# A change to a kernel

A Trainium2 kernel in raw Bass. Each change is traced through the code before it is run; then its result is given, and at the end why.

## The inputs

From the reference program:

~~~python
D_MODEL = 1024
BATCH = 1
SEQ = 512
DEPTH = 2
DEC_BATCH = 8
DEC_SEQ = 1
PAST_LEN = 4096
PAGE_SIZE = 128
N_META = 16
N_MIXERS = 2
N_RET_LAYERS = (DEPTH + 1) // 2
N_CONV_LAYERS = DEPTH // 2
RET_HEADS = 4
RET_DK = D_MODEL // RET_HEADS
RET_DV = 2 * RET_DK
RET_VDIM = RET_HEADS * RET_DV
RET_IN = 2 * D_MODEL + 2 * RET_VDIM
RET_CHUNK = 128
ROPE_BASE = 10000.0
CONV_DIM = D_MODEL
CONV_WIDTH = 3
D_FF = 2816
FFN_CONV_WIDTH = 3
NORM_EPS = 1e-6
GN_EPS = 1e-6
kernel_name = "retnet_shortconv_convffn_decoder_step"
_drawn_inputs = setup_inputs
def setup_inputs(seed: int = 0) -> dict:
    key = jax.random.key(seed)
    ks = jax.random.split(key, 20)
    nrm = jax.random.normal
    f32 = jnp.float32
    return {
        "x_prompt": nrm(ks[0], (BATCH, SEQ, D_MODEL), f32),
        "x_sample": nrm(ks[1], (DEC_BATCH, DEC_SEQ, D_MODEL), f32),
        "state_ret": 0.05 * nrm(ks[2], (N_RET_LAYERS, DEC_BATCH, RET_HEADS, RET_DK, RET_DV), f32),
        "state_conv": nrm(ks[3], (N_CONV_LAYERS, DEC_BATCH, CONV_WIDTH - 1, CONV_DIM), f32),
        "state_ffn": nrm(ks[4], (DEPTH, DEC_BATCH, FFN_CONV_WIDTH - 1, D_FF), f32),
        "meta_tokens": nrm(ks[5], (N_META, D_MODEL), f32),
        "norm_mix": 1.0 + 0.05 * nrm(ks[6], (DEPTH, D_MODEL), f32),
        "norm_ffn": 1.0 + 0.05 * nrm(ks[7], (DEPTH, D_MODEL), f32),
        "norm_final": 1.0 + 0.05 * nrm(ks[8], (D_MODEL,), f32),
        "w_ret_in": nrm(ks[9], (N_RET_LAYERS, D_MODEL, RET_IN), f32) * D_MODEL ** -0.5,
        "w_ret_out": nrm(ks[10], (N_RET_LAYERS, RET_VDIM, D_MODEL), f32) * RET_VDIM ** -0.5,
        "w_sc_in": nrm(ks[11], (N_CONV_LAYERS, D_MODEL, 3 * CONV_DIM), f32) * D_MODEL ** -0.5,
        "w_sc_conv": nrm(ks[12], (N_CONV_LAYERS, CONV_WIDTH, CONV_DIM), f32) * CONV_WIDTH ** -0.5,
        "w_sc_out": nrm(ks[13], (N_CONV_LAYERS, CONV_DIM, D_MODEL), f32) * CONV_DIM ** -0.5,
        "w_ffn_in": nrm(ks[14], (DEPTH, D_MODEL, 2 * D_FF), f32) * D_MODEL ** -0.5,
        "w_ffn_conv": nrm(ks[15], (DEPTH, FFN_CONV_WIDTH, D_FF), f32) * FFN_CONV_WIDTH ** -0.5,
        "b_ffn_conv": 0.02 * nrm(ks[16], (DEPTH, D_FF), f32),
        "w_ffn_out": nrm(ks[17], (DEPTH, D_FF, D_MODEL), f32) * D_FF ** -0.5,
    }
def setup_inputs(seed=0):
    import zlib
    import numpy as np
    out = dict(_drawn_inputs(seed))
    spreads = {}
    factors = {'b_ffn_conv': 3.849}
    for name, (base, spread) in spreads.items():
        noise = np.random.default_rng([zlib.crc32(name.encode()), seed]).standard_normal(out[name].shape)
        drawn = base * np.exp(spread * noise) if base else spread * noise
        out[name] = __import__('jax').numpy.asarray(drawn.astype(out[name].dtype))
    for name, factor in factors.items():
        out[name] = (out[name] * factor).astype(out[name].dtype)
    return out
~~~

## The kernel

This version passes the check below. Parts that the changes do not touch are left out, as marked.

~~~python
from contextlib import ExitStack
import numpy as np
import concourse.bass as bass
from concourse import mybir
F32 = mybir.dt.float32
F32R = mybir.dt.float32r
ACT = mybir.ActivationFunctionType
ALU = mybir.AluOpType
P = 128
D = 1024
KD = D // P
N_META, SEQ, NB = 16, 512, 8
TP = N_META + SEQ
T = TP + NB
HEADS, DK, DV = 4, 256, 512
VDIM = HEADS * DV
DFF = 2816
JF = DFF // P
PAST = 4096
EPS = 1e-6
BLK = [(128 * j, min(128, TP - 128 * j)) for j in range(5)]
PCOL = [0, 536, 936, 1208, 1352]
PTOT = 1376
CUT = 256
TILE = 32
C_RET = 8
N_RET = T - C_RET
N_SC = T - 12
UNIT = 1024
NR, NS = 2, 4
U_HEAD = 16
U_FFN_IN = [HEADS * U_HEAD, HEADS * U_HEAD + 44 + 22 + 24 + 8]
U_FFN_OUT = [u + 44 for u in U_FFN_IN]
U_SC_IN = U_FFN_OUT[0] + 22
U_SC_OUT = U_SC_IN + 24
U_ALL = U_FFN_OUT[1] + 22
X_SETUP = 0
PAIR_A, PAIR_B = (1, 2), (0, 3)
PAIRS = (PAIR_A, PAIR_B)
INNER = (1, 2, 3, 1)
DOWN = PAIR_A + PAIR_B
XW_RET = X_SETUP + 8 * HEADS
XW_FFN = [XW_RET + 8, XW_RET + 24]
XW_SC = XW_RET + 16
N_CONST = 9
PR_ZERO = N_CONST + 2
K_LAG = 2
Z_AT = (2, 4, 7, 8)
SEED = 3
FF_CONV, FF_BIAS, FF_ROWS = 32, 38, 40
D_MIX, D_FFN, D_FINAL, D_CONV, D_STATE, D_ROWS = 0, 2, 4, 5, 8, 24
def build(nc, io):
    ctx = ExitStack()
    def sem(name):
        return ctx.enter_context(nc.semaphore(name))
    def sb(name, shape, dt=F32, scope=ctx):
        return scope.enter_context(nc.sbuf_tensor(name, shape, dt))
    with ctx:
        X = sb("x_res", [P, KD, T])
        with ExitStack() as s0:
            YT = sb("y_t", [P, KD, 520], scope=s0)
        HH = sb("h_hi", [P, KD * T + P], F32R)
        HL = sb("h_lo", [P, KD * T + P], F32R)
        RAW = sb("w_raw", [P, NR, UNIT])
        WH = sb("w_hi", [P, NS, UNIT], F32R)
        WL = sb("w_lo", [P, NS, UNIT], F32R)
        TMP = sb("tmp", [P, 5, T])
        R = sb("rms", [P, T])
        RN = sb("rms_rows", [P, 5])
        CF = sb("ffn_consts", [P, JF, FF_ROWS])
        CD = sb("model_consts", [P, KD, D_ROWS])
        GF = [sb(f"ffn_last{l}", [P, 10, JF]) for l in range(2)]
        GC = sb("conv_last", [P, 10, KD])
        IDENT = sb("ident", [P, P])
        MEAN_D = sb("mean_d", [P, P])
        MEAN_V = sb("mean_v", [P, P])
        EPST = sb("eps", [P, 1])
        HT = sb("h_tail", [P, KD, TILE])
        SEEDT = sb("seed", [P, 8])
        SEL = sb("row_sum", [P, NB])
        KV = TMP[:].rearrange("p a n -> p (a n)")[:, 2 * T:2 * T + 2 * DV]
        VT = TMP[:, 4, 0:P]
        PS = ctx.enter_context(nc.psum_tensor("ps", [P, 8, 512], F32))
        VSCR = nc.dram_tensor("v_scratch", (NB, DV), F32, kind="Internal").ap()
        with ExitStack() as s1:
            SQ = sb("x_squares", [P, KD, T], scope=s1)
        with ExitStack() as s2:
            with ExitStack() as s3:
                VB = sb("v_bcast", [P, NB, DV], scope=s3)
            ZRH = sb("ret_z_hi", [P, 4, N_RET], F32R, scope=s2)
            ZRL = sb("ret_z_lo", [P, 4, N_RET], F32R, scope=s2)
            S = sb("states", [P, NB, 2 * DV], scope=s2)
            O = sb("q_k_or_out", [P, 4, T], scope=s2)
            Q, K = O[:, 0:2, :], O[:, 2:4, :]
            V = sb("v_rows", [P, 5, DV], scope=s2)
            KN = sb("k_rows", [P, 5, DK], scope=s2)
            G = sb("gate", [P, 4 * N_RET], scope=s2)
            PR = sb("scores", [P, PTOT], scope=s2)
            OS = sb("dec_out_rows", [P, DV], scope=s2)
            QG = sb("dec_q", [P, 2, NB], scope=s2)
            QM = sb("dec_q_spread", [P, 2, 96], scope=s2)
            KD8 = sb("dec_k", [P, 2, NB], scope=s2)
            DEC = sb("decay", [P, TP + 6 + 24], scope=s2)
            COS = sb("cos_r", [P, T], scope=s2)
            SIN = sb("sin_r", [P, T], scope=s2)
        with ExitStack() as s4:
            ZH = sb("z_hi", [P, JF, N_SC], F32R, scope=s4)
            ZL = sb("z_lo", [P, JF, N_SC], F32R, scope=s4)
        with ExitStack() as s5:
            YN = sb("y_rows", [P, 4, D], scope=s5)
            YS = sb("y_samples", [P, KD, NB], scope=s5)
        const_in, ffn_in, tab_in = sem("const_in"), sem("ffn_in"), sem("tab_in")
        x_in = [sem(f"x_in{k}") for k in range(KD)]
# ... lines 114 to 128 left out
        stat_done, rows_stat = sem("stat_done"), sem("rows_stat")
        score_done, knat_done, kv_done = sem("score_done"), sem("knat_done"), sem("kv_done")
        inner_done, samp_done, ot_done = sem("inner_done"), sem("samp_done"), sem("ot_done")
        gstat_done, gate2_done = sem("gstat_done"), sem("gate2_done")
        y_t = sem("y_t_done")
        down_done = sem("down_done")
        hi_ready = sem("hi_ready")
        h_hi, h_sq, rstd, rows_rstd = sem("h_hi_ready"), sem("h_sq"), sem("rstd"), sem("rows_rstd")
        v_ready, kn_ready, kv_ready = sem("v_ready"), sem("kn_ready"), sem("kv_ready")
        samp_kv, o_ready, os_ready = sem("samp_kv"), sem("o_ready"), sem("os_ready")
        o_sq, g_std, g_silu, z_hi = sem("o_sq"), sem("g_std"), sem("g_silu"), sem("ret_z_hi_ready")
        conv_some, ff_silu, ff_hi = sem("conv_some"), sem("ff_silu"), sem("ff_hi")
        end_act, warm, y_ready = sem("end_act"), sem("warm"), sem("y_ready")
        lo_ready = sem("lo_ready")
        x_written, prep_step, cr_ready = sem("x_written"), sem("prep_step"), sem("cos_r_ready")
        h_lo, ss_sum, r_ready, rn_ready = sem("h_lo_ready"), sem("ss_sum"), sem("r_ready"), sem("rn_ready")
# ... lines 145 to 147 left out
        up_read = sem("up_read")
        conv_sum, gate_read, ff_mul, ff_lo = sem("conv_sum"), sem("gate_read"), sem("ff_mul"), sem("ff_lo")
        sc_read, sc_step = sem("sc_read"), sem("sc_step")
        y_out, ys_out, ys_sent = sem("y_out"), sem("ys_out"), sem("ys_sent")
        v_some, sel_ready = sem("v_some"), sem("sel_ready")
        gf_kept, gc_kept = sem("gf_kept"), sem("gc_kept")
        def spans(w):
            w0 = w + (-w) % 4
            at = 0 if w0 == w else 512 - w0
            return ((0, at, w0), (1, 0, 2 * w - w0))
        def halves(ap, a=2):
            if a == 2 and spans(ap.shape[-1] // 2)[0][1]:
                return ap
            return ap.rearrange("p (a n) -> p a n", a=a)
        def slot(s, w):
            at = spans(w)[0][1]
            if at:
                return PS[:].rearrange("p b n -> p (b n)")[:, 1024 * s + at:1024 * s + at + 2 * w]
            return PS[:, 2 * s:2 * s + 2, 0:w]
        def h_cols(t, k, c, n):
            return t[:, k * T + c:k * T + c + n]
# ... lines 169 to 171 left out
        def _(pool):
            pool.memset(IDENT[:], 0.0).then_inc(const_ready, 1)
            pool.memset(MEAN_D[:], 1.0 / D).then_inc(const_ready, 1)
            pool.memset(MEAN_V[:], 1.0 / DV).then_inc(const_ready, 1)
            pool.memset(EPST[:], EPS).then_inc(const_ready, 1)
            pool.memset(HH[:, KD * T:].bitcast(F32), 0.0).then_inc(const_ready, 1)
            pool.memset(HL[:, KD * T:].bitcast(F32), 0.0).then_inc(const_ready, 1)
            pool.memset(HT[:], 0.0).then_inc(const_ready, 1)
            pool.memset(TMP[:, 3, 0:NB], 0.0).then_inc(const_ready, 1)
            pool.wait_ge(const_ready, 1)
            pool.affine_select(out=IDENT[:], in_=IDENT[:], compare_op=ALU.not_equal, fill=1.0, base=0,
                               pattern=[[-1, P]], channel_multiplier=1).then_inc(const_ready, 1)
            pool.memset(SEEDT[:, 0:1], 0.0).then_inc(unit_done, NS)
            pool.memset(SEEDT[:, 1:2], 0.0).then_inc(hi_ready, NR)
            pool.memset(SEEDT[:, 2:3], 0.0).then_inc(lo_ready, NR)
            pool.memset(SEEDT[:, 3:4], 0.0).then_inc(up_read, SEED)
            pool.memset(SEEDT[:, 4:5], 0.0).then_inc(sc_read, SEED)
            pool.memset(QM[:], 0.0).then_inc(const_ready, 1)
            pool.memset(PR[:, TP:T], 0.0).then_inc(const_ready, 1)
            pool.wait_ge(ys_out, 1)
            pool.dma_start(io["y_sample"], YS[:].rearrange("p k b -> p (k b)")).then_inc(ys_sent, 16)
        @block.sync
        def _(sp):
# ... lines 195 to 202 left out
            def in_heads(h, n):
                if 6 <= n <= 9:
                    sp.wait_ge(tail_read, 4 * h + (n - 5))
                load(n, U_HEAD, h)
            def x_tile(k):
                sp.dma_start(X[:, k, :], io["x_all"][:, k, :]).then_inc(x_in[k], 16)
            st_in = io["state_ret"][0].rearrange("b h (i e) v -> b h i (e v)", e=2)
            st_out = io["ret_s"][0].rearrange("b h (i e) v -> b h i (e v)", e=2)
            kv_dst = io["ret_p"][0, 0].rearrange("h (i e) v -> h i (e v)", e=2)
            sp.dma_start(RAW[:, 0, 0:512], w_all[0, :, 0:512]).then_inc(half_in, 16)
            x_tile(0)
            sp.dma_start(CD[:], io["model_consts"]).then_inc(const_in, 16)
            sp.dma_start(RAW[:, 0, 512:], w_all[0, :, 512:]).then_inc(raw_in[0], 16)
            x_tile(1)
            in_heads(0, 1)
            x_tile(2)
            x_tile(3)
            in_heads(0, 2)
            x_tile(4)
# ... lines 222 to 227 left out
            def head(h, first):
# ... lines 229 to 238 left out
                    sp.dma_start(S[:, b, :], st_in[b, h]).then_inc(s_in[b], 16)
                    if b == 3:
                        in_heads(h, 6)
                for n in range(7, 14):
                    in_heads(h, n)
                sp.wait_ge(v_tail, 4 * h + 4)
                sp.dma_start(VSCR, V[16:24, 4, :]).then_inc(v_sent, 16)
                sp.wait_ge(v_sent, 16 * h + 16)
                for half in range(2):
                    b = half * NB // 2
                    sp.dma_start(VB[:, b:b + NB // 2, :], VSCR[b:b + NB // 2, :].partition_broadcast(P)).then_inc(vb_in[half], 16)
                sp.wait_ge(kv_ready, h + 1)
                sp.dma_start(kv_dst[h], KV).then_inc(kv_sent, 16)
                for b in range(NB):
                    sp.wait_ge(s_upd, NB * h + (b + 1))
# ... lines 254 to 261 left out
            def ffn_units(l):
                with sp.Fori(0, JF // 2) as i:
                    for n in range(4):
                        load(U_FFN_IN[l] + n, 4, i)
                for n in range(22):
                    load(U_FFN_OUT[l] + n)
                    if n == 4:
                        sp.wait_ge(gf_kept, JF * (l + 1))
                        sp.dma_start(io["ffn_last"][l], GF[l][:].rearrange("p t j -> p (t j)")).then_inc(sent, 16)
# ... lines 271 to 276 left out
            sp.wait_ge(gc_kept, KD)
            sp.dma_start(io["conv_last"], GC[:].rearrange("p t j -> p (t j)")).then_inc(sent, 16)
            ffn_units(1)
            for b in range(4):
                sp.wait_ge(y_out, b + 1)
                sp.wait_ge(end_act, b + 1)
                sp.dma_start(io["y_prompt"][0, P * b:P * (b + 1), :], YN[:, b, :]).then_inc(sent, 16)
            sp.wait_ge(copied, 48)
            sp.wait_ge(sent, 16 * (4 + 2 + 1))
            sp.wait_ge(ys_sent, 16)
        @block.tensor
        def _(pe):
            mm = pe.matmul
            def three(s, w, lhs, xh, xl, first, last):
                wh, wl = lhs
                for n, (a, b) in enumerate(((wh, xh), (wh, xl), (wl, xh))):
                    lo = 0
                    for half, at, n_col in spans(w):
                        out = mm(PS[:, 2 * s + half, at:at + n_col], a, b[:, lo:lo + n_col],
                                 start=first and n == 0, stop=last and n == 2)
                        lo += n_col
                return out
            def unit_ready(c, m=0, i=0):
                pe.wait_ge(lo_ready, m * i + (NR + c + 1))
            def lhs_pair(c, kk, e):
                lo = kk * 256 + e * P
                return WH[:, c % NS, lo:lo + P], WL[:, c % NS, lo:lo + P]
# ... lines 304 to 534 left out
            def ffn(l, norm):
                c0, n_in = (8, 528) if l == 0 else (12, 524)
                w, wo = n_in // 2, (n_in - 4) // 2
                u0 = U_FFN_IN[l]
                x_all = XW_RET if l == 0 else XW_SC
                def body(i, first):
                    if first:
                        pe.wait_ge(x_written, x_all - 2)
                        pair_of_k(c0, PAIR_A, u0, w, h_ready=8 * norm, between=lambda: norm_statistic(norm, x_all, n_in))
                        pe.wait_ge(rstd, norm + 1)
                    else:
                        pe.wait_ge(up_read, 2 * i + (JF * l + SEED))
                        pair_of_k(c0, PAIR_A, u0, w, 4, i)
                        pe.wait_ge(gate_read, 2 * i + JF * l)
                    pair_of_k(c0 + 4, PAIR_B, u0 + 2, wo, 4, i)
                body(0, True)
                with pe.Fori(1, JF // 2) as i:
                    body(i, False)
                for n in range(22):
                    g, v = divmod(n, 11)
                    c = U_FFN_OUT[l] + n
                    unit_ready(c)
                    order = [(kk, t) for kk in range(2) for t in range(4)]
                    if v == 10:
                        order = [(kk, t) for t in range(4) for kk in range(2)]
                    for kk, t in order:
                        j = 2 * v + kk
                        if g == 0 and t == 0:
                            pe.wait_ge(ff_lo, JF * l + 8 * l + j + 1)
                        if j == 0:
                            if g == 1:
                                pe.wait_ge(x_written, XW_FFN[l] - 8 + t + 1)
                            elif t == 0:
                                pe.wait_ge(up_read, JF * (l + 1) + SEED)
                            elif t >= 2:
                                pe.wait_ge(gate_read, JF * (l + 1) + t - 3)
                        at = kk * 512 + t * P
                        out = three(DOWN[t], wo, (WH[:, c % NS, at:at + P], WL[:, c % NS, at:at + P]),
                                    ZH[:, j, 0:2 * wo], ZL[:, j, 0:2 * wo], j == 0, j == JF - 1)
                        if v == 10 and kk == 1 and t < 3:
                            out.then_inc(down_done, 1)
                    out.then_inc(unit_done, 1)
            ffn(0, 1)
            w = N_SC // 2
            def sc_body(i, first):
                for pair in range(2):
                    for which in range(3):
                        slots = PAIRS[(pair + which) % 2]
                        n = pair * 6 + which * 2
                        if first and n == 0:
                            pe.wait_ge(x_written, XW_FFN[0] - 2)
                            pair_of_k(12, slots, U_SC_IN, w, h_ready=16,
                                      between=lambda: norm_statistic(2, XW_FFN[0], N_SC))
                            pe.wait_ge(rstd, 3)
                        else:
                            if not (first and n == 2):
                                pe.wait_ge(sc_read, 12 * i + (n - 2 + SEED))
                            pair_of_k(12, slots, U_SC_IN + n, w, 12, i)
# ... lines 593 to 610 left out
                        out = three(slots[e], w, lhs_pair(c, kk, e), ZH[:, k, :], ZL[:, k, :], k == 0, k == KD - 1)
                out.then_inc(unit_done, 1)
            ffn(1, 3)
            def y_rows(bank, b, half):
                n = P if b < 4 else NB
                for k in range(4 * half, 4 * half + 4):
                    if b == 0:
                        pe.wait_ge(y_ready, k + 1)
                    out = pe.transpose(PS[0:n, bank, (k % 4) * P:(k % 4 + 1) * P], YT[:, k, b * P:b * P + n], IDENT[:])
                out.then_inc(y_t, 1)
            pe.wait_ge(x_written, XW_FFN[1] - 2)
            for b in range(4):
                y_rows(2 + b, b, 0)
            pe.wait_ge(x_written, XW_FFN[1])
            def y_statistic(tile, first):
                for b in range(4):
                    mm(PS[:, 7, b:b + 1], TMP[:, tile, b * P:b * P + P], MEAN_D[:, 0:1], start=first and b == 0, stop=False)
                return mm(PS[:, 7, 8:16], MEAN_D[:], TMP[:, tile, SEQ:SEQ + NB], start=False, stop=not first)
            pe.wait_ge(ss_sum, 34)
            y_statistic(2, True)
            pe.wait_ge(h_sq, 40)
            y_statistic(1, False).then_inc(rows_stat, 1)
            for b in range(3):
                y_rows((0, 1, 6)[b], b, 1)
            pe.wait_ge(rows_rstd, 4)
            y_rows(7, 3, 1)
        @block.scalar
        def _(act):
            fn = act.activation
            def split_hi(c, m=0, i=0):
                act.wait_ge(unit_done, m * i + (c + 1))
                rounds = c // NR + 1
                act.wait_ge(raw_in[c % NR], (16 * m // NR) * i + 16 * rounds)
                fn(WH[:, c % NS, :], RAW[:, c % NR, :], ACT.Copy).then_inc(hi_ready, 1)
            def norm_tile(k, norm, c, n, g):
                if g is not None:
                    fn(h_cols(HH, k, c, n), X[:, k, c:c + n], ACT.Copy, scale=CD[:, k, g:g + 1]).then_inc(h_hi, 1)
                elif k < KD - 1:
                    fn(YT[:, k, :], X[:, k, c:c + n], ACT.Copy, scale=CD[:, k, D_FINAL:D_FINAL + 1]).then_inc(y_ready, 1)
                if k >= 2:
                    act.wait_ge(ss_sum, 7 * norm + k - 1)
                fn(TMP[:, k % 2, 0:n], X[:, k, c:c + n], ACT.Square).then_inc(h_sq, 1)
                if g is None and k == KD - 1:
                    fn(YT[:, k, :], X[:, k, c:c + n], ACT.Copy, scale=CD[:, k, D_FINAL:D_FINAL + 1]).then_inc(y_ready, 1)
            def root(s, w, dst, done):
                fn(dst, slot(s, w), ACT.Sqrt, bias=EPST[:]).then_inc(done, 1)
            act.wait_ge(const_ready, N_CONST)
            fn(SEEDT[:, 7:8], EPST[:], ACT.Square).then_inc(warm, 1)
# ... lines 659 to 661 left out
            def square_x(k):
                fn(SQ[:, k, :], X[:, k, :], ACT.Square).then_inc(h_sq, 1)
# ... lines 664 to 682 left out
            def head(h, first, last):
# ... lines 684 to 702 left out
                def outer(b):
                    if b in (0, NB // 2):
                        act.wait_ge(vb_in[b // (NB // 2)], 16 * h + 16)
                    if b >= 2:
                        act.wait_ge(s_upd, 8 * h + (b - 1))
                    for e in range(2):
                        at = (b % 2) * 1024 + e * DV
                        fn(G[:, at:at + DV], VB[:, b, :], ACT.Copy, scale=KD8[:, e, b:b + 1]).then_inc(samp_kv, 1)
                outer(0)
                outer(1)
                act.wait_ge(kv_done, h + 1)
                fn(KV, PS[:, 6:8, :].rearrange("p e v -> p (e v)"), ACT.Copy).then_inc(kv_ready, 1)
                act.wait_ge(samp_done, h + 1)
                fn(OS[:], PS[:, 1, :], ACT.Copy).then_inc(os_ready, 1)
                for dt in range(4):
                    outer(dt + 2)
                    act.wait_ge(inner_done, 4 * h + (dt + 1))
                    at = 1024 * INNER[dt] + CUT
# ... lines 721 to 761 left out
            def ffn(l, norm_no):
                c0, n_in = (8, 528) if l == 0 else (12, 524)
                n_out, u0 = n_in - 4, U_FFN_IN[l]
                def body(i, first):
                    split_hi(u0 + NS, 4, i)
                    if first:
                        act.wait_ge(stat_done, norm_no + 1)
                        root(3, n_in // 2, halves(R[:, c0:]), rstd)
                    split_hi(u0 + 1 + NS, 4, i)
                    for t in range(2):
                        act.wait_ge(up_read, 2 * i + (JF * l + SEED + t + 1))
                        j = 2 * i + t
                        fn(TMP[:, 2 + t, 0:n_out - NB], TMP[:, t, 2:n_out - 6], ACT.Identity,
                           bias=CF[:, bass.ds(j, 1), FF_BIAS + l], scale=CF[:, bass.ds(j, 1), FF_CONV + 3 * l]).then_inc(conv_some, 1)
                        fn(TMP[:, 2 + t, n_out - NB:n_out], CF[:, bass.ds(j, 1), 16 * l:16 * l + NB].rearrange("p o b -> p (o b)"),
                           ACT.Copy).then_inc(conv_some, 1)
                    split_hi(u0 + 2 + NS, 4, i)
                    for t in range(2):
                        act.wait_ge(conv_sum, 4 * i + (2 * JF * l + 3 + t))
                        fn(TMP[:, 2 + t, 0:n_out], TMP[:, 2 + t, 0:n_out], ACT.Silu).then_inc(ff_silu, 1)
                    split_hi(u0 + 3 + NS, 4, i)
                    for t in range(2):
                        act.wait_ge(ff_mul, 2 * i + (JF * l + t + 1))
                        fn(ZH[:, bass.ds(2 * i + t, 1), 0:n_out].rearrange("p o n -> p (o n)"), TMP[:, 2 + t, 0:n_out],
                           ACT.Copy).then_inc(ff_hi, 1)
                body(0, True)
                with act.Fori(1, JF // 2) as i:
                    body(i, False)
            def down_norm(l, norm_no, c, n, g):
                for m in range(22):
                    if m % 11 == 10:
                        for k in range(4 * (m // 11), 4 * (m // 11) + 4):
                            act.wait_ge(x_written, XW_FFN[l] - 8 + k + 1)
                            norm_tile(k, norm_no, c, n, g)
                    c_u = U_FFN_OUT[l] + m + NS
                    if c_u < U_ALL:
                        split_hi(c_u)
# ... lines 799 to 829 left out
            ffn(1, 3)
            fn(SEEDT[:, 6:7], EPST[:], ACT.Sqrt).then_inc(warm, 1)
            down_norm(1, 4, 16, 520, None)
            act.wait_ge(rows_stat, 2)
            fn(RN[:, 0:4], PS[:, 7, 0:4], ACT.Sqrt, bias=EPST[:]).then_inc(rows_rstd, 1)
            fn(R[:, 0:NB], PS[:, 7, 8:16], ACT.Sqrt, bias=EPST[:]).then_inc(rows_rstd, 1)
            act.wait_ge(rn_ready, 3)
            for b in range(3):
                act.wait_ge(y_t, 5 + b)
                fn(YN[:, b, 512:], PS[:, (0, 1, 6)[b], :], ACT.Copy, scale=RN[:, b:b + 1]).then_inc(end_act, 1)
            act.wait_ge(y_t, 8)
            fn(YN[:, 3, 512:], PS[:, 7, :], ACT.Copy, scale=RN[:, 3:4]).then_inc(end_act, 1)
        @block.vector
        def _(dve):
            tt, ts, stt = dve.tensor_tensor, dve.tensor_scalar, dve.scalar_tensor_tensor
# ... lines 845 to 847 left out
            def norm_tile(k, norm, c, n, g):
                if g is not None:
                    dve.wait_ge(h_hi, 8 * norm + k + 1)
                    stt(h_cols(HL, k, c, n), X[:, k, c:c + n], CD[:, k, g:g + 1], h_cols(HH, k, c, n).bitcast(F32),
                        ALU.mult, ALU.subtract).then_inc(h_lo, 1)
                dve.wait_ge(h_sq, 8 * norm + k + 1)
                if k == 1:
                    tt(TMP[:, 2, 0:n], TMP[:, 0, 0:n], TMP[:, 1, 0:n], ALU.add).then_inc(ss_sum, 1)
                elif k > 1 and (g is not None or k < KD - 1):
                    dve.wait_ge(ss_sum, 7 * norm + k - 1)
                    tt(TMP[:, 2, 0:n], TMP[:, 2, 0:n], TMP[:, k % 2, 0:n], ALU.add).then_inc(ss_sum, 1)
            dve.wait_ge(const_ready, N_CONST)
            for r in (0, 4):
# ... lines 861 to 1020 left out
                def normalise(dt):
                    tt(O[:, dt, C_RET:], O[:, dt, C_RET:], TMP[:, 4, 0:N_RET], ALU.mult).then_inc(z_mul, 1)
# ... lines 1023 to 1069 left out
            def ffn(l, norm_no):
                c0, n_in = (8, 528) if l == 0 else (12, 524)
                n_out, w, u0 = n_in - 4, n_in // 2, U_FFN_IN[l]
                def body(i, first):
                    split_lo(u0 + NS, 4, i)
                    if first:
                        dve.wait_ge(rstd, norm_no + 1)
                        dve.reciprocal(R[:, c0:], R[:, c0:]).then_inc(r_ready, 1)
                        dve.wait_ge(r_ready, norm_no + 1)
                        if l == 1:
                            dve.wait_ge(ff_hi, JF + 8)
                    else:
                        dve.wait_ge(ff_hi, 2 * i + (JF + 8) * l)
                    dve.wait_ge(unit_done, 4 * i + (u0 + NS + 2))
                    for t in range(2):
                        tt(halves(TMP[:, t, 0:n_in]), slot(PAIR_A[t], w), halves(R[:, c0:]), ALU.mult).then_inc(up_read, 1)
                    split_lo(u0 + 1 + NS, 4, i)
                    for t in range(2):
                        j = 2 * i + t
                        dve.wait_ge(up_read, 2 * i + (JF * l + SEED + t + 1))
                        ts(GF[l][:, :, bass.ds(j, 1)].rearrange("p n o -> p (n o)"), TMP[:, t, n_in - 10:n_in], 1.0, None, ALU.mult).then_inc(gf_kept, 1)
                        dve.wait_ge(conv_some, 4 * i + ((2 * JF + 16) * l + 2 * t + 2))
                        stt(TMP[:, 2 + t, 0:n_out - NB], TMP[:, t, 3:n_out - 5], CF[:, bass.ds(j, 1), FF_CONV + 3 * l + 1],
                            TMP[:, 2 + t, 0:n_out - NB], ALU.mult, ALU.add).then_inc(conv_sum, 1)
                    for t in range(2):
                        j = 2 * i + t
                        dve.wait_ge(conv_sum, 4 * i + (2 * JF * l + 2))
                        stt(TMP[:, 2 + t, 0:n_out], TMP[:, t, 4:n_in], CF[:, bass.ds(j, 1), FF_CONV + 3 * l + 2],
                            TMP[:, 2 + t, 0:n_out], ALU.mult, ALU.add).then_inc(conv_sum, 1)
                    split_lo(u0 + 2 + NS, 4, i)
                    dve.wait_ge(conv_sum, 4 * i + (2 * JF * l + 4))
                    dve.wait_ge(unit_done, 4 * i + (u0 + NS + 4))
                    for t in range(2):
                        tt(halves(TMP[:, t, 4:n_in]), slot(PAIR_B[t], n_out // 2), halves(R[:, c0 + 4:]), ALU.mult).then_inc(gate_read, 1)
                    split_lo(u0 + 3 + NS, 4, i)
                    for t in range(2):
                        dve.wait_ge(gate_read, 2 * i + (JF * l + t + 1))
                        dve.wait_ge(ff_silu, 2 * i + (JF * l + t + 1))
                        tt(TMP[:, 2 + t, 0:n_out], TMP[:, 2 + t, 0:n_out], TMP[:, t, 4:n_in], ALU.mult).then_inc(ff_mul, 1)
                    for t in range(2):
                        dve.wait_ge(ff_hi, 2 * i + ((JF + 8) * l + t + 1))
                        z = bass.ds(2 * i + t, 1)
                        tt(ZL[:, z, 0:n_out].rearrange("p o n -> p (o n)"), TMP[:, 2 + t, 0:n_out],
                           ZH[:, z, 0:n_out].rearrange("p o n -> p (o n)").bitcast(F32), ALU.subtract).then_inc(ff_lo, 1)
                body(0, True)
                with dve.Fori(1, JF // 2) as i:
                    body(i, False)
            def down_norm(l, norm_no, c, n, g):
                n_out = 524 - 4 * l
                for m in range(22):
                    c_u = U_FFN_OUT[l] + m + NS
                    if m % 11 == 10:
                        grp = m // 11
                        for t in range(5):
                            if t < 3:
                                dve.wait_ge(down_done, 6 * l + 3 * grp + t + 1)
                            elif t == 3:
                                dve.wait_ge(unit_done, c_u + 1)
                            if t < 4:
                                x = halves(X[:, 4 * grp + t, T - n_out:])
                                tt(x, x, slot(DOWN[t], n_out // 2), ALU.add).then_inc(x_written, 1)
                            if t > 0:
                                dve.wait_ge(x_written, XW_FFN[l] - 8 + 4 * grp + t)
                                norm_tile(4 * grp + t - 1, norm_no, c, n, g)
                    if c_u < U_ALL:
                        split_lo(c_u)
# ... lines 1136 to 1203 left out
                        norm_tile(k, 3, 12, 524, D_FFN + 1)
            ffn(1, 3)
            down_norm(1, 4, 16, 520, None)
            dve.wait_ge(rows_rstd, 4)
            dve.reciprocal(RN[:, 0:4], RN[:, 0:4]).then_inc(rn_ready, 1)
            dve.reciprocal(R[:, 0:NB], R[:, 0:NB]).then_inc(rn_ready, 1)
            dve.wait_ge(rn_ready, 4)
            dve.wait_ge(y_ready, KD)
            wide = [P, KD, NB]
            tt(YS[:], YT[:, :, SEQ:], R[:, 0:NB].rearrange("p (o b) -> p o b", o=1).broadcast_to(wide), ALU.mult).then_inc(ys_out, 1)
            for b in range(4):
                ts(YN[:, b, 0:512], PS[:, 2 + b, :], RN[:, b:b + 1], None, ALU.mult).then_inc(y_out, 1)
def shape_constants():
    pos = np.concatenate([np.arange(TP), np.full(NB, PAST)]).astype(np.float32)
    exponent = np.arange(DK // 2, dtype=np.float32) * (np.float32(1.0) / np.float32(DK // 2 - 1))
# ... lines 1219 to 1265 left out
def feature_major(rows):
    n, width = rows.shape
    return rows.reshape(n, width // P, P).transpose(2, 1, 0)
_INS = ["state_ret", "state_conv", "state_ffn"]
_OUTS = [("y_prompt", (1, SEQ, D)), ("y_sample", (P, KD * NB)), ("ret_p", (1, 1, HEADS, DK, DV)),
         ("ret_s", (1, NB, HEADS, DK, DV)), ("ffn_last", (2, P, 10 * JF)), ("conv_last", (P, 10 * KD)),
         ("ffn_s0", (2, NB, DFF)), ("conv_s0", (NB, D))]
def kernel(**inputs):
# ... lines 1274 to 1276 left out
    arrays, io = {}, {}
# ... lines 1278 to 1286 left out
    for name, a in given.items():
        a = np.ascontiguousarray(a)
        arrays[f"in_{name}_dram"] = a
        io[name] = nc.dram_tensor(f"in_{name}_dram", a.shape, mybir.dt.from_np(a.dtype), kind="ExternalInput").ap()
    for name, shape in _OUTS:
        io[name] = nc.dram_tensor(f"out_{name}_dram", shape, F32, kind="ExternalOutput").ap()
# ... lines 1293 to 1302 left out
~~~

## The check

Each version is built for the chip and then run in the instruction-level simulator with its race detector on. The run must end, and the outputs must be finite and agree with the reference within bounds. A version can fail by a data race, a semaphore race, a deadlock, NaN or inf, wrong values, a read of memory that it has not written, or a refusal by the build. The simulator fills memory that was never written with NaN and refuses most reads of bytes that still belong to an earlier tile. The race detector takes semaphore waits and drains, with what follows from them, as order. Queue order serves between TensorE's matmuls and transposes, except in the row-tile case below; on another engine it does not order a compute instruction's write after an earlier compute instruction's read, whatever the distance. It also counts as data races, when nothing orders them, two engines on one PSUM bank and 32-partition quadrant, reads included; two matmuls from different row tiles of one tiling mode into one bank and quadrant; and two Pool instructions in which different Q7 cores both read or both write the same 16 partitions, the cores being counted from each operand's start partition. A wait on an engine's compute instruction covers its earlier compute instructions. Most reads of SBUF or PSUM bytes last written under another tensor's name are refused, padding included.

## Change 1, to the kernel above

~~~diff
--- before.py
+++ after.py
@@ -47,6 +47,12 @@
 K_LAG = 2
 Z_AT = (2, 4, 7, 8)
 SEED = 3
+FIN_A = (0, 256)
+FIN_B = (256, 520)
+FIN_SQ = (0, 1, 3, 4)
+FIN_STAT = (3, 7)
+FIN_ROWS_DVE = (1, 3, 4, 5)
+FIN_ROWS_ACT = (1, 1, 2, 3)
 FF_CONV, FF_BIAS, FF_ROWS = 32, 38, 40
 D_MIX, D_FFN, D_FINAL, D_CONV, D_STATE, D_ROWS = 0, 2, 4, 5, 8, 24
 def build(nc, io):
@@ -130,7 +136,6 @@
         score_done, knat_done, kv_done = sem("score_done"), sem("knat_done"), sem("kv_done")
         inner_done, samp_done, ot_done = sem("inner_done"), sem("samp_done"), sem("ot_done")
         gstat_done, gate2_done = sem("gstat_done"), sem("gate2_done")
-        y_t = sem("y_t_done")
         down_done = sem("down_done")
         hi_ready = sem("hi_ready")
         h_hi, h_sq, rstd, rows_rstd = sem("h_hi_ready"), sem("h_sq"), sem("rstd"), sem("rows_rstd")
@@ -138,7 +143,7 @@
         samp_kv, o_ready, os_ready = sem("samp_kv"), sem("o_ready"), sem("os_ready")
         o_sq, g_std, g_silu, z_hi = sem("o_sq"), sem("g_std"), sem("g_silu"), sem("ret_z_hi_ready")
         conv_some, ff_silu, ff_hi = sem("conv_some"), sem("ff_silu"), sem("ff_hi")
-        end_act, warm, y_ready = sem("end_act"), sem("warm"), sem("y_ready")
+        warm, y_ready = sem("warm"), sem("y_ready")
         lo_ready = sem("lo_ready")
         x_written, prep_step, cr_ready = sem("x_written"), sem("prep_step"), sem("cos_r_ready")
         h_lo, ss_sum, r_ready, rn_ready = sem("h_lo_ready"), sem("ss_sum"), sem("r_ready"), sem("rn_ready")
@@ -148,7 +153,10 @@
         up_read = sem("up_read")
         conv_sum, gate_read, ff_mul, ff_lo = sem("conv_sum"), sem("gate_read"), sem("ff_mul"), sem("ff_lo")
         sc_read, sc_step = sem("sc_read"), sem("sc_step")
-        y_out, ys_out, ys_sent = sem("y_out"), sem("ys_out"), sem("ys_sent")
+        ys_out, ys_sent = sem("ys_out"), sem("ys_sent")
+        fin_acc, fin_x, fin_sq, fin_sum = sem("fin_acc"), sem("fin_x"), sem("fin_sq"), sem("fin_sum")
+        fin_y, fin_stat, fin_root, fin_rn = sem("fin_y"), sem("fin_stat"), sem("fin_root"), sem("fin_rn")
+        fin_t, rows_act, rows_dve = sem("fin_t"), sem("rows_act"), sem("rows_dve")
         v_some, sel_ready = sem("v_some"), sem("sel_ready")
         gf_kept, gc_kept = sem("gf_kept"), sem("gc_kept")
         def spans(w):
@@ -210,12 +218,9 @@
             st_out = io["ret_s"][0].rearrange("b h (i e) v -> b h i (e v)", e=2)
             kv_dst = io["ret_p"][0, 0].rearrange("h (i e) v -> h i (e v)", e=2)
             sp.dma_start(RAW[:, 0, 0:512], w_all[0, :, 0:512]).then_inc(half_in, 16)
-            x_tile(0)
-            sp.dma_start(CD[:], io["model_consts"]).then_inc(const_in, 16)
+            x_tile(1)
             sp.dma_start(RAW[:, 0, 512:], w_all[0, :, 512:]).then_inc(raw_in[0], 16)
-            x_tile(1)
             in_heads(0, 1)
-            x_tile(2)
             x_tile(3)
             in_heads(0, 2)
             x_tile(4)
@@ -239,7 +244,7 @@
                     sp.dma_start(S[:, b, :], st_in[b, h]).then_inc(s_in[b], 16)
                     if b == 3:
                         in_heads(h, 6)
-                for n in range(7, 14):
+                for n in range(7, 11):
                     in_heads(h, n)
                 sp.wait_ge(v_tail, 4 * h + 4)
                 sp.dma_start(VSCR, V[16:24, 4, :]).then_inc(v_sent, 16)
@@ -247,6 +252,8 @@
                 for half in range(2):
                     b = half * NB // 2
                     sp.dma_start(VB[:, b:b + NB // 2, :], VSCR[b:b + NB // 2, :].partition_broadcast(P)).then_inc(vb_in[half], 16)
+                for n in range(11, 14):
+                    in_heads(h, n)
                 sp.wait_ge(kv_ready, h + 1)
                 sp.dma_start(kv_dst[h], KV).then_inc(kv_sent, 16)
                 for b in range(NB):
@@ -278,8 +285,8 @@
             sp.dma_start(io["conv_last"], GC[:].rearrange("p t j -> p (t j)")).then_inc(sent, 16)
             ffn_units(1)
             for b in range(4):
-                sp.wait_ge(y_out, b + 1)
-                sp.wait_ge(end_act, b + 1)
+                sp.wait_ge(rows_dve, FIN_ROWS_DVE[b])
+                sp.wait_ge(rows_act, FIN_ROWS_ACT[b])
                 sp.dma_start(io["y_prompt"][0, P * b:P * (b + 1), :], YN[:, b, :]).then_inc(sent, 16)
             sp.wait_ge(copied, 48)
             sp.wait_ge(sent, 16 * (4 + 2 + 1))
@@ -550,7 +557,19 @@
                 body(0, True)
                 with pe.Fori(1, JF // 2) as i:
                     body(i, False)
-                for n in range(22):
+                parts = ((0, 256, 256), (1, 0, 264)) if l == 1 else spans(wo)
+                def down(t, c, j, kk, only=None):
+                    at = kk * 512 + t * P
+                    wh, wl = WH[:, c % NS, at:at + P], WL[:, c % NS, at:at + P]
+                    for q, (a, z) in enumerate(((wh, ZH), (wh, ZL), (wl, ZH))):
+                        lo = 0
+                        for half, to, n_col in parts:
+                            if only in (None, half):
+                                out = mm(PS[:, 2 * DOWN[t] + half, to:to + n_col], a, z[:, j, lo:lo + n_col],
+                                         start=j == 0 and q == 0, stop=j == JF - 1 and q == 2)
+                            lo += n_col
+                    return out
+                for n in range(22 if l == 0 else 20):
                     g, v = divmod(n, 11)
                     c = U_FFN_OUT[l] + n
                     unit_ready(c)
@@ -568,12 +587,61 @@
                                 pe.wait_ge(up_read, JF * (l + 1) + SEED)
                             elif t >= 2:
                                 pe.wait_ge(gate_read, JF * (l + 1) + t - 3)
-                        at = kk * 512 + t * P
-                        out = three(DOWN[t], wo, (WH[:, c % NS, at:at + P], WL[:, c % NS, at:at + P]),
-                                    ZH[:, j, 0:2 * wo], ZL[:, j, 0:2 * wo], j == 0, j == JF - 1)
+                        out = down(t, c, j, kk)
                         if v == 10 and kk == 1 and t < 3:
                             out.then_inc(down_done, 1)
                     out.then_inc(unit_done, 1)
+                if l == 1:
+                    final(down)
+            def final(down):
+                def finish(half):
+                    for t in range(4):
+                        for v in (9, 10):
+                            if half == 0 and t == 0:
+                                unit_ready(U_FFN_OUT[1] + 11 + v)
+                            for kk in range(2):
+                                out = down(t, U_FFN_OUT[1] + 11 + v, 2 * v + kk, kk, half)
+                        out.then_inc(fin_acc, 1)
+                        yield t
+                def add_squares(tile, half, first):
+                    bank = FIN_STAT[half]
+                    for b in (2 * half, 2 * half + 1):
+                        out = mm(PS[:, bank, 300 + b:301 + b], TMP[:, tile, b * P:b * P + P], MEAN_D[:, 0:1],
+                                 start=first and b == 2 * half, stop=not first and half == 0 and b == 1)
+                    if half == 1:
+                        out = mm(PS[:, bank, 308:316], MEAN_D[:], TMP[:, tile, SEQ:SEQ + NB], start=False, stop=not first)
+                    return out
+                def y_statistic(half):
+                    pe.wait_ge(fin_sum, 3 * half + 3)
+                    add_squares(2, half, True)
+                    pe.wait_ge(fin_sq, 4 * half + 4)
+                    add_squares(FIN_SQ[3], half, False).then_inc(fin_stat, 1)
+                def y_rows(bank, b, ks):
+                    for k in ks:
+                        out = pe.transpose(PS[:, bank, (k % 4) * P:(k % 4 + 1) * P], YT[:, k, b * P:b * P + P], IDENT[:])
+                    out.then_inc(fin_t, 1)
+                for t in finish(0):
+                    pass
+                for t in finish(1):
+                    if t == 0:
+                        y_statistic(0)
+                    if t == 1:
+                        pe.wait_ge(fin_x, 4)
+                        pe.wait_ge(y_ready, 4)
+                        y_rows(0, 0, range(4))
+                        pe.wait_ge(fin_y, 4)
+                        y_rows(2, 0, range(4, 8))
+                y_rows(4, 1, range(4))
+                y_rows(6, 1, range(4, 8))
+                pe.wait_ge(rows_dve, 1)
+                y_rows(0, 2, range(4))
+                y_statistic(1)
+                pe.wait_ge(fin_x, 8)
+                pe.wait_ge(fin_y, 8)
+                y_rows(3, 2, range(4, 8))
+                pe.wait_ge(rows_act, 1)
+                y_rows(2, 3, range(4))
+                y_rows(5, 3, range(4, 8))
             ffn(0, 1)
             w = N_SC // 2
             def sc_body(i, first):
@@ -611,32 +679,12 @@
                         out = three(slots[e], w, lhs_pair(c, kk, e), ZH[:, k, :], ZL[:, k, :], k == 0, k == KD - 1)
                 out.then_inc(unit_done, 1)
             ffn(1, 3)
-            def y_rows(bank, b, half):
-                n = P if b < 4 else NB
-                for k in range(4 * half, 4 * half + 4):
-                    if b == 0:
-                        pe.wait_ge(y_ready, k + 1)
-                    out = pe.transpose(PS[0:n, bank, (k % 4) * P:(k % 4 + 1) * P], YT[:, k, b * P:b * P + n], IDENT[:])
-                out.then_inc(y_t, 1)
-            pe.wait_ge(x_written, XW_FFN[1] - 2)
-            for b in range(4):
-                y_rows(2 + b, b, 0)
-            pe.wait_ge(x_written, XW_FFN[1])
-            def y_statistic(tile, first):
-                for b in range(4):
-                    mm(PS[:, 7, b:b + 1], TMP[:, tile, b * P:b * P + P], MEAN_D[:, 0:1], start=first and b == 0, stop=False)
-                return mm(PS[:, 7, 8:16], MEAN_D[:], TMP[:, tile, SEQ:SEQ + NB], start=False, stop=not first)
-            pe.wait_ge(ss_sum, 34)
-            y_statistic(2, True)
-            pe.wait_ge(h_sq, 40)
-            y_statistic(1, False).then_inc(rows_stat, 1)
-            for b in range(3):
-                y_rows((0, 1, 6)[b], b, 1)
-            pe.wait_ge(rows_rstd, 4)
-            y_rows(7, 3, 1)
         @block.scalar
         def _(act):
             fn = act.activation
+            act.dma_start(X[:, 0, :], io["x_all"][:, 0, :]).then_inc(x_in[0], 16)
+            act.dma_start(CD[:], io["model_consts"]).then_inc(const_in, 16)
+            act.dma_start(X[:, 2, :], io["x_all"][:, 2, :]).then_inc(x_in[2], 16)
             def split_hi(c, m=0, i=0):
                 act.wait_ge(unit_done, m * i + (c + 1))
                 rounds = c // NR + 1
@@ -645,13 +693,11 @@
             def norm_tile(k, norm, c, n, g):
                 if g is not None:
                     fn(h_cols(HH, k, c, n), X[:, k, c:c + n], ACT.Copy, scale=CD[:, k, g:g + 1]).then_inc(h_hi, 1)
-                elif k < KD - 1:
+                else:
                     fn(YT[:, k, :], X[:, k, c:c + n], ACT.Copy, scale=CD[:, k, D_FINAL:D_FINAL + 1]).then_inc(y_ready, 1)
                 if k >= 2:
                     act.wait_ge(ss_sum, 7 * norm + k - 1)
                 fn(TMP[:, k % 2, 0:n], X[:, k, c:c + n], ACT.Square).then_inc(h_sq, 1)
-                if g is None and k == KD - 1:
-                    fn(YT[:, k, :], X[:, k, c:c + n], ACT.Copy, scale=CD[:, k, D_FINAL:D_FINAL + 1]).then_inc(y_ready, 1)
             def root(s, w, dst, done):
                 fn(dst, slot(s, w), ACT.Sqrt, bias=EPST[:]).then_inc(done, 1)
             act.wait_ge(const_ready, N_CONST)
@@ -708,12 +754,12 @@
                     for e in range(2):
                         at = (b % 2) * 1024 + e * DV
                         fn(G[:, at:at + DV], VB[:, b, :], ACT.Copy, scale=KD8[:, e, b:b + 1]).then_inc(samp_kv, 1)
-                outer(0)
-                outer(1)
                 act.wait_ge(kv_done, h + 1)
                 fn(KV, PS[:, 6:8, :].rearrange("p e v -> p (e v)"), ACT.Copy).then_inc(kv_ready, 1)
                 act.wait_ge(samp_done, h + 1)
                 fn(OS[:], PS[:, 1, :], ACT.Copy).then_inc(os_ready, 1)
+                outer(0)
+                outer(1)
                 for dt in range(4):
                     outer(dt + 2)
                     act.wait_ge(inner_done, 4 * h + (dt + 1))
@@ -789,7 +835,7 @@
                     body(i, False)
             def down_norm(l, norm_no, c, n, g):
                 for m in range(22):
-                    if m % 11 == 10:
+                    if m % 11 == 10 and (g is not None or m == 10):
                         for k in range(4 * (m // 11), 4 * (m // 11) + 4):
                             act.wait_ge(x_written, XW_FFN[l] - 8 + k + 1)
                             norm_tile(k, norm_no, c, n, g)
@@ -830,15 +876,39 @@
             ffn(1, 3)
             fn(SEEDT[:, 6:7], EPST[:], ACT.Sqrt).then_inc(warm, 1)
             down_norm(1, 4, 16, 520, None)
-            act.wait_ge(rows_stat, 2)
-            fn(RN[:, 0:4], PS[:, 7, 0:4], ACT.Sqrt, bias=EPST[:]).then_inc(rows_rstd, 1)
-            fn(R[:, 0:NB], PS[:, 7, 8:16], ACT.Sqrt, bias=EPST[:]).then_inc(rows_rstd, 1)
-            act.wait_ge(rn_ready, 3)
-            for b in range(3):
-                act.wait_ge(y_t, 5 + b)
-                fn(YN[:, b, 512:], PS[:, (0, 1, 6)[b], :], ACT.Copy, scale=RN[:, b:b + 1]).then_inc(end_act, 1)
-            act.wait_ge(y_t, 8)
-            fn(YN[:, 3, 512:], PS[:, 7, :], ACT.Copy, scale=RN[:, 3:4]).then_inc(end_act, 1)
+            def fin_square(half, t):
+                c0, c1 = (FIN_A, FIN_B)[half]
+                act.wait_ge(fin_x, 4 * half + t + 1)
+                if half == 0 and t < 2:
+                    act.wait_ge(ss_sum, 31)
+                fn(TMP[:, FIN_SQ[t], c0:c1], X[:, 4 + t, 16 + c0:16 + c1], ACT.Square).then_inc(fin_sq, 1)
+            def fin_scale(half, t):
+                c0, c1 = (FIN_A, FIN_B)[half]
+                fn(YT[:, 4 + t, c0:c1], X[:, 4 + t, 16 + c0:16 + c1], ACT.Copy, scale=CD[:, 4 + t, D_FINAL:D_FINAL + 1]).then_inc(fin_y, 1)
+            def fin_rows(b, half, bank):
+                fn(YN[:, b, 512 * half:512 * half + 512], PS[:, bank, :], ACT.Copy, scale=RN[:, b:b + 1]).then_inc(rows_act, 1)
+            for t in range(4):
+                fin_square(0, t)
+                fin_scale(0, t)
+            act.wait_ge(fin_stat, 1)
+            fn(RN[:, 0:2], PS[:, FIN_STAT[0], 300:302], ACT.Sqrt, bias=EPST[:]).then_inc(fin_root, 1)
+            for t in range(2):
+                fin_square(1, t)
+                fin_scale(1, t)
+            act.wait_ge(fin_rn, 1)
+            act.wait_ge(fin_t, 2)
+            fin_rows(0, 1, 2)
+            for t in range(2, 4):
+                fin_square(1, t)
+                fin_scale(1, t)
+            act.wait_ge(fin_stat, 2)
+            fn(RN[:, 2:4], PS[:, FIN_STAT[1], 302:304], ACT.Sqrt, bias=EPST[:]).then_inc(fin_root, 1)
+            fn(R[:, 0:NB], PS[:, FIN_STAT[1], 308:316], ACT.Sqrt, bias=EPST[:]).then_inc(fin_root, 1)
+            act.wait_ge(fin_rn, 2)
+            act.wait_ge(fin_t, 6)
+            fin_rows(2, 1, 3)
+            act.wait_ge(fin_t, 8)
+            fin_rows(3, 1, 5)
         @block.vector
         def _(dve):
             tt, ts, stt = dve.tensor_tensor, dve.tensor_scalar, dve.scalar_tensor_tensor
@@ -853,7 +923,7 @@
                 dve.wait_ge(h_sq, 8 * norm + k + 1)
                 if k == 1:
                     tt(TMP[:, 2, 0:n], TMP[:, 0, 0:n], TMP[:, 1, 0:n], ALU.add).then_inc(ss_sum, 1)
-                elif k > 1 and (g is not None or k < KD - 1):
+                elif k > 1:
                     dve.wait_ge(ss_sum, 7 * norm + k - 1)
                     tt(TMP[:, 2, 0:n], TMP[:, 2, 0:n], TMP[:, k % 2, 0:n], ALU.add).then_inc(ss_sum, 1)
             dve.wait_ge(const_ready, N_CONST)
@@ -1118,7 +1188,7 @@
                 n_out = 524 - 4 * l
                 for m in range(22):
                     c_u = U_FFN_OUT[l] + m + NS
-                    if m % 11 == 10:
+                    if m % 11 == 10 and (g is not None or m == 10):
                         grp = m // 11
                         for t in range(5):
                             if t < 3:
@@ -1126,8 +1196,12 @@
                             elif t == 3:
                                 dve.wait_ge(unit_done, c_u + 1)
                             if t < 4:
-                                x = halves(X[:, 4 * grp + t, T - n_out:])
-                                tt(x, x, slot(DOWN[t], n_out // 2), ALU.add).then_inc(x_written, 1)
+                                if l == 0:
+                                    x, part = halves(X[:, t + 4 * grp, T - n_out:]), slot(DOWN[t], n_out // 2)
+                                else:
+                                    x = X[:, t, T - n_out:]
+                                    part = PS[:].rearrange("p b n -> p (b n)")[:, 1024 * DOWN[t] + 256:1024 * DOWN[t] + 776]
+                                tt(x, x, part, ALU.add).then_inc(x_written, 1)
                             if t > 0:
                                 dve.wait_ge(x_written, XW_FFN[l] - 8 + 4 * grp + t)
                                 norm_tile(4 * grp + t - 1, norm_no, c, n, g)
@@ -1204,15 +1278,53 @@
                         norm_tile(k, 3, 12, 524, D_FFN + 1)
             ffn(1, 3)
             down_norm(1, 4, 16, 520, None)
-            dve.wait_ge(rows_rstd, 4)
-            dve.reciprocal(RN[:, 0:4], RN[:, 0:4]).then_inc(rn_ready, 1)
-            dve.reciprocal(R[:, 0:NB], R[:, 0:NB]).then_inc(rn_ready, 1)
-            dve.wait_ge(rn_ready, 4)
-            dve.wait_ge(y_ready, KD)
+            def fin_add(half, t):
+                c0, c1 = (FIN_A, FIN_B)[half]
+                at = 256 if half == 0 else 0
+                dve.wait_ge(fin_acc, 4 * half + t + 1)
+                x = X[:, 4 + t, 16 + c0:16 + c1]
+                tt(x, x, PS[:, 2 * DOWN[t] + half, at:at + c1 - c0], ALU.add).then_inc(fin_x, 1)
+            def fin_sums(half, t):
+                c0, c1 = (FIN_A, FIN_B)[half]
+                dve.wait_ge(fin_sq, 4 * half + t + 1)
+                if t == 0:
+                    dve.wait_ge(ss_sum, 31)
+                else:
+                    dve.wait_ge(fin_sum, 3 * half + t)
+                acc = TMP[:, 2, c0:c1]
+                tt(acc, acc, TMP[:, FIN_SQ[t], c0:c1], ALU.add).then_inc(fin_sum, 1)
+            def fin_rows(b, half, bank):
+                ts(YN[:, b, 512 * half:512 * half + 512], PS[:, bank, :], RN[:, b:b + 1], None, ALU.mult).then_inc(rows_dve, 1)
+            fin_add(0, 0)
+            for t in range(3):
+                fin_add(0, t + 1)
+                fin_sums(0, t)
+            fin_add(1, 0)
+            dve.wait_ge(fin_root, 1)
+            dve.reciprocal(RN[:, 0:2], RN[:, 0:2]).then_inc(fin_rn, 1)
+            fin_add(1, 1)
+            fin_sums(1, 0)
+            dve.wait_ge(fin_rn, 1)
+            dve.wait_ge(fin_t, 1)
+            fin_rows(0, 0, 0)
+            fin_add(1, 2)
+            fin_sums(1, 1)
+            fin_add(1, 3)
+            fin_sums(1, 2)
+            dve.wait_ge(fin_t, 4)
+            fin_rows(1, 0, 4)
+            fin_rows(1, 1, 6)
+            dve.wait_ge(fin_root, 3)
+            dve.reciprocal(RN[:, 2:4], RN[:, 2:4]).then_inc(fin_rn, 1)
+            dve.reciprocal(R[:, 0:NB], R[:, 0:NB]).then_inc(fin_rn, 1)
+            dve.wait_ge(fin_rn, 3)
+            dve.wait_ge(fin_t, 5)
+            fin_rows(2, 0, 0)
+            dve.wait_ge(fin_y, 8)
             wide = [P, KD, NB]
             tt(YS[:], YT[:, :, SEQ:], R[:, 0:NB].rearrange("p (o b) -> p o b", o=1).broadcast_to(wide), ALU.mult).then_inc(ys_out, 1)
-            for b in range(4):
-                ts(YN[:, b, 0:512], PS[:, 2 + b, :], RN[:, b:b + 1], None, ALU.mult).then_inc(y_out, 1)
+            dve.wait_ge(fin_t, 7)
+            fin_rows(3, 0, 2)
 def shape_constants():
     pos = np.concatenate([np.arange(TP), np.full(NB, PAST)]).astype(np.float32)
     exponent = np.arange(DK // 2, dtype=np.float32) * (np.float32(1.0) / np.float32(DK // 2 - 1))
~~~

### Trace

1. Hunks in order.
   - Constants: FIN_A/FIN_B column halves, FIN_SQ TMP rows, FIN_STAT banks 3 and 7, row counts.
   - Semaphores: `y_t`, `end_act`, `y_out` go; `fin_*`, `rows_act`, `rows_dve` come.
   - Sync start: tiles 0 and 2 of X, and CD, leave this queue.
   - Sync head: units 11 to 13 load after the VB broadcasts.
   - Sync tail: output waits become `rows_dve` and `rows_act`.
   - Tensor ffn: new `parts` and `down`; 20 units for l == 1, then `final(down)`; the old tail is removed.
   - Scalar: three DMAs at its start; `norm_tile` simplified; `outer(0)`, `outer(1)` moved later; `down_norm` drops group 1 of the last norm; new finish.
   - Vector: the same drop in `down_norm`, a new slice of PS for l == 1, new finish with `fin_add`, `fin_sums`, `fin_rows`.

2. DMA moves. The Scalar queue now issues X[:, 0], CD and X[:, 2] with `x_in[0]`, `const_in`, `x_in[2]`, 16 each. Each semaphore still gets one DMA's increment, so a wait for 16 keeps its meaning. These are plain copies, and the Trainium skill's DMA page counts a DMA from ACT as hardware descriptor generation, as from SP. Legal.

3. Does moving `outer(0)` behind `samp_done` close a cycle? Before, `outer(2)` to `outer(7)` already came after `act.wait_ge(samp_done, h + 1)`, so `samp_done` could be reached with six samples' products missing; a decode over all samples cannot need them. Whether it needed the first two lies in `head`, partly left out. Likewise `v_tail` ahead of units 11 to 13 rests on left-out lines: per head, 1536 columns over 8 k-tiles make 12 input units, so the V units are likely within the ten loaded. No printed line shows a cycle.

4. PSUM map for l == 1: wo = 260, `parts` = ((0, 256, 256), (1, 0, 264)). DOWN = (1, 2, 0, 3). So t = 0 uses bank 2 columns 256 to 511 and bank 3 columns 0 to 263; t = 1 banks 4, 5; t = 2 banks 0, 1; t = 3 banks 6, 7. Vector's `1024 * DOWN[t] + 256` to `+ 776` is the same 520 columns. Each matmul stays in one bank. X columns 16 to 535 are also 520. Agreed.

5. Units. The loop runs n = 0 to 19, `final` takes 20 and 21. Their `unit_done` is no longer raised; who needs it? `split_hi` runs only for `c_u < U_ALL`, so it asks at most for U_ALL, which the seed of 4 plus U_ALL - 4 finished units gives. Finished units are U_ALL - 2, enough. `down_norm` at m = 10 asks for unit 10. Closed.

6. Dropped group 1: `x_written` stops at XW_FFN[1] - 4. The tensor side's g == 1, j == 0 waits need XW_FFN[1] - 8 + 1 to + 4, all reached. The removed waits on XW_FFN[1] - 2 and XW_FFN[1] went with the old tail. `ss_sum` for norm 4 reaches 28 + 3 = 31, the value used by `fin_square` and `fin_sums`. Closed.

7. First half of the finish. TensorE: `finish(0)` gives `fin_acc` 1 to 4. Vector `fin_add(0, t)` waits t + 1 and reads banks 2, 4, 0, 6. Scalar squares after `fin_x` t + 1 into TMP rows 0, 1, 3, 4, columns 0 to 255. `fin_sums(0, 0..2)` raise `fin_sum` to 3. In `fin_sums(0, 0)` the wait on `fin_sq` 1 needs only `fin_x` 1, so it moves. TensorE's half-1 matmuls write banks 3, 5, 1, 7, apart from these reads. Ordered.

8. Now `finish(1)` at t = 0. TensorE ends t = 0 in bank 3 (2 * 1 + 1), `out.then_inc(fin_acc, 1)` makes 5, and the yield runs `y_statistic(0)`: `pe.wait_ge(fin_sum, 3)`, then `add_squares(2, 0, True)` writes `PS[:, bank, 300 + b:301 + b]` with bank = FIN_STAT[0] = 3, columns 300 and 301, all 128 partitions. Later `pe.wait_ge(fin_sq, 4)` and two more matmuls there.
   Who reads bank 3 meanwhile? Vector, after `fin_sums(0, 2)`, runs `fin_add(1, 0)`: `dve.wait_ge(fin_acc, 5)`, then reads `PS[:, 2 * DOWN[0] + 1, 0:264]`, also bank 3.

9. Is that read ordered before the statistic? The order needed would be `fin_x` 5, which `fin_add(1, 0)` raises. `y_statistic(0)` waits on `fin_sum` 3, raised by `fin_sums(0, 2)`, which stands before `fin_add(1, 0)` in the Vector queue, so it covers nothing of that read. `fin_sq` 4 comes from `fin_square(0, 3)`, which waits `fin_x` 4, one short of 5. The reverse order, statistic before read, would need Vector to wait first for something that follows the statistic, such as `fin_stat` or `fin_root`; `fin_acc` 5 is raised before the statistic, and `dve.wait_ge(fin_root, 1)` stands after `fin_add(1, 0)`. So nothing orders the two.
   The columns differ (0 to 263 against 300 and 301), but the Trainium skill's PSUM page says two engines collide on one bank and quadrant even at disjoint columns. The first statistic also has start set; it clears bits only, after the t = 0 sum is complete, so the sum itself is intact.

10. The same gap touches Scalar: `fn(RN[:, 0:2], PS[:, FIN_STAT[0], 300:302], ...)` waits `fin_stat` 1, which carries no `fin_x` 5 either, and so is unordered with Vector's read of bank 3. That is a read against a read on one bank, also counted.

11. Second statistic, bank 7: `y_statistic(1)` waits `fin_sum` 6, raised by `fin_sums(1, 2)`, which follows `fin_add(1, 3)` on bank 7. A wait on an engine's compute instruction covers its earlier compute instructions, so this one is ordered. The contrast shows that bank 3 lacks this cover.

12. Transposes. Banks 0 and 2 follow `fin_x` 4; 4 and 6 follow that too. Bank 0 again waits `rows_dve` 1. Bank 3 waits `fin_x` 8 and `fin_y` 8, the latter after Scalar's root read. Bank 2 waits `rows_act` 1, and bank 5's last reader, `fin_add(1, 1)`, is under `fin_x` 8. YT is covered by `y_ready` 4, `fin_y` 4 and 8. Fine.

13. Output counts: `rows_dve` runs row 0 → 1, row 1 → 2 and 3, row 2 → 4, row 3 → 5; `rows_act` rows 0, 2, 3 → 1, 2, 3. FIN_ROWS_DVE = (1, 3, 4, 5) and FIN_ROWS_ACT = (1, 1, 2, 3) agree.

14. Weighing. Values and counts work out, and no cycle is visible in the finish. The fault is bank 3: TensorE's first statistic and Vector's `fin_add(1, 0)` are both released around `fin_acc` 5 and `fin_sum` 3, with no order between them on any schedule. The forecast is a data race as a PSUM bank conflict; left-out head lines remain a smaller risk.

Verdict before the run: it fails with a data race (chance of passing: 6 in 100).

### Result

The version failed with a data race.

~~~text
PsumBankConflict: PSUM bank conflict (core 0): DVE READ(ps) and the earlier PE WRITE(ps) both use PSUM bank 3, partitions 0-31, and nothing orders them: the earlier instruction is PE instruction #11018 and engine DVE is only synchronized with PE instructions through #11014.
Prior Instruction I-8857 :  PE Matmult out=[dt.float32@ps_set+1837:[[4096, 128], [1, 1]]] in=[dt.float32@mean_d_set:[[128, 128], [1, 1]], dt.float32@tmp_set+2272:[[2680, 128], [1, 128]]] start_tensor_calc=False stop_tensor_calc=True tile_size=(128, 128) tile_position=(0, 0)  update:S[fin_stat]++1
Current Instruction I-11804 : DVE TensorTensor wait:S[fin_acc]>=5 out=[dt.float32@x_res_set+2416:[[4288, 128], [1, 264]]] in=[dt.float32@x_res_set+2416:[[4288, 128], [1, 264]], dt.float32@ps_set+1536:[[4096, 128], [1, 264]]] op=AluOpType.add  update:S[fin_x]++1
~~~

## Trying a fix

Step 9 found this: PE instruction #11018 is the last matmul of `y_statistic(0)`, column 301 of bank 3 (1837 = 1536 + 301). The DVE add waiting `fin_acc` 5 is `fin_add(1, 0)`, synchronized only through #11014. The repair must put `fin_x` 5 before the statistic; this also cures step 10.

~~~diff
--- before.py
+++ after.py
@@ -625,4 +625,5 @@
                 for t in finish(1):
                     if t == 0:
+                        pe.wait_ge(fin_x, 5)
                         y_statistic(0)
                     if t == 1:
~~~

`fin_x` 5 is raised by `fin_add(1, 0)`, so bank 3 is read before any statistic matmul writes it, and Scalar's root follows through `fin_stat` 1. No cycle: that add needs only `fin_acc` 5, raised before the yield, and stands ahead of `dve.wait_ge(fin_root, 1)`. No count changes. The remaining risk is a fault later in the finish that this one hid; recounted waits for banks 0, 2, 5 and 7 show none. Chance of passing: 93 in 100.

The patched version passed the check.

The run confirms that the wait for `fin_x` 5 cures the conflict under this check; the patched version was not run on a chip. It gives up the overlap of `fin_add(1, 0)` with the first statistic and with what follows it in TensorE's queue, such as the half-1 matmuls of t = 1. "The repair must put `fin_x` 5 before the statistic" is too strong: another bank is possible, though bank 4, already read under `fin_sum` 3, would need a guard between Scalar's root read and its transposes. "needs only `fin_acc` 5" is false: queue order also puts `fin_sums(0, 2)`, with its `fin_sq` 3, first.

## Why change 1 failed

The rule is the check's, and the Trainium skill's PSUM page agrees: two engines conflict by bank and quadrant, whatever the columns. Before the change the statistic in bank 7 came after `pe.wait_ge(x_written, XW_FFN[1])`, so Vector had read every finished sum. `fin_sum` 3 gives no such cover for half 1.

A chip can be harmed: that page gives PSUM_COLLISION and wrong read data if the accesses overlap in time (not run).

The trace in hindsight. Steps 8 and 9 decided it. There are two slips. In step 3, "the ten loaded" is a miscount, because units 0 to 10 are eleven; the argument is unchanged. In step 7, "needs only `fin_x` 1" is false, because `fin_square(0, 0)` also waits for `ss_sum` 31; that count is reached earlier, so nothing changes. Step 10's second pair has no run of its own; in the patched version `fin_stat` 1 follows `fin_x` 5, so Scalar's root is ordered too. Step 3 rested partly on the left-out lines of `head`; the patched version leaves those moves alone and passed, which settles that doubt for the check.

To carry over. When a statistic is put into spare columns of a PSUM bank that holds a finished sum, check that its matmuls and the other engine's read of that bank are ordered, one way or the other, because conflicts go by bank and quadrant, not by column.
